# A change to a kernel

A Trainium2 kernel in raw Bass. Each change is traced through the code before it is run; then its result is given, and at the end why.

## The inputs

From the reference program:

~~~python
D_MODEL = 1024
BATCH = 1
SEQ = 256
DEPTH = 1
GDN_HEADS = 8
GDN_DK = 128
GDN_DV = 128
GDN_CONV = 4
GDN_CHUNK = 64
NSA_HEADS = 8
NSA_GROUPS = 2
NSA_DH = 128
CMP_BLOCK = 32
CMP_STRIDE = 16
CMP_HIDDEN = 256
SEL_BLOCK = 64
SEL_TOPN = 16
WINDOW = 512
NSA_Q_BLOCK = 32
FORCE_BONUS = 1000.0
REL_BUCKETS = 32
REL_MAX_DIST = 1024
FFN_HIDDEN = ((8 * D_MODEL + 3 * 256 - 1) // (3 * 256)) * 256
NORM_EPS = 1e-6
GDN_QK_W = GDN_HEADS * GDN_DK
GDN_V_W = GDN_HEADS * GDN_DV
NSA_W = NSA_HEADS * NSA_DH
NSA_KV_W = NSA_GROUPS * NSA_DH
IN_SPLITS = (GDN_QK_W, GDN_QK_W, GDN_V_W, GDN_V_W, GDN_HEADS, GDN_HEADS,
             NSA_W, 6 * NSA_KV_W, 3 * NSA_HEADS, 2 * D_MODEL)
IN_WIDTH = sum(IN_SPLITS)
kernel_name = "hybrid_gdn_nsa_gated_merge_swiglu"
_drawn_inputs = setup_inputs
def setup_inputs(seed: int = 0) -> dict:
    key = jax.random.key(seed)
    ks = jax.random.split(key, 21)
    L = DEPTH
    f32 = jnp.float32
    def nrm(k, shape, scale):
        return jax.random.normal(k, shape, f32) * scale
    dt = jnp.exp(jax.random.uniform(ks[5], (L, GDN_HEADS), f32, math.log(1e-3), math.log(1e-1)))
    return {
        "x": nrm(ks[0], (BATCH, SEQ, D_MODEL), 1.0),
        "norm1_w": 1.0 + nrm(ks[1], (L, D_MODEL), 0.02),
        "w_in": nrm(ks[2], (L, D_MODEL, IN_WIDTH), D_MODEL ** -0.5),
        "conv_w": nrm(ks[3], (L, GDN_CONV, 2 * GDN_QK_W + GDN_V_W), GDN_CONV ** -0.5),
        "a_log": jnp.log(jax.random.uniform(ks[4], (L, GDN_HEADS), f32, 1.0, 16.0)),
        "dt_bias": dt + jnp.log(-jnp.expm1(-dt)),
        "gdn_norm_w": 1.0 + nrm(ks[6], (L, GDN_DV), 0.02),
        "cmp_pe": nrm(ks[7], (L, 2, CMP_BLOCK, NSA_DH), 0.02),
        "cmp_w1": nrm(ks[8], (L, 2, CMP_BLOCK * NSA_DH, CMP_HIDDEN), (CMP_BLOCK * NSA_DH) ** -0.5),
        "cmp_w2": nrm(ks[9], (L, 2, CMP_HIDDEN, NSA_DH), CMP_HIDDEN ** -0.5),
        "q_norm_w": 1.0 + nrm(ks[10], (L, NSA_DH), 0.02),
        "k_norm_w": 1.0 + nrm(ks[11], (L, 3, NSA_DH), 0.02),
        "rel_bias": nrm(ks[12], (REL_BUCKETS, NSA_HEADS), 0.5),
        "w_proj_a": nrm(ks[13], (L, GDN_V_W, D_MODEL), GDN_V_W ** -0.5),
        "w_proj_b": nrm(ks[14], (L, NSA_W, D_MODEL), NSA_W ** -0.5),
        "w_out": nrm(ks[15], (L, D_MODEL, D_MODEL), D_MODEL ** -0.5),
        "norm2_w": 1.0 + nrm(ks[16], (L, D_MODEL), 0.02),
        "w_gate": nrm(ks[17], (L, D_MODEL, FFN_HIDDEN), D_MODEL ** -0.5),
        "w_up": nrm(ks[18], (L, D_MODEL, FFN_HIDDEN), D_MODEL ** -0.5),
        "w_down": nrm(ks[19], (L, FFN_HIDDEN, D_MODEL), FFN_HIDDEN ** -0.5),
    }
def setup_inputs(seed=0):
    import zlib
    import numpy as np
    out = dict(_drawn_inputs(seed))
    spreads = {}
    factors = {'norm1_w': 4.28,
     'gdn_norm_w': 8.0,
     'cmp_pe': 43.521,
     'q_norm_w': 8.0,
     'k_norm_w': 8.0,
     'norm2_w': 13.517,
     'rel_bias': 4.98}
    for name, (base, spread) in spreads.items():
        noise = np.random.default_rng([zlib.crc32(name.encode()), seed]).standard_normal(out[name].shape)
        drawn = base * np.exp(spread * noise) if base else spread * noise
        out[name] = jnp.asarray(drawn.astype(out[name].dtype))
    for name, factor in factors.items():
        out[name] = (out[name] * factor).astype(out[name].dtype)
    return out
~~~

## The kernel

This version passes the check below. Parts that the changes do not touch are left out, as marked.

~~~python
import math
from contextlib import ExitStack
import concourse.bass as bass
import numpy as np
from concourse import mybir
D_MODEL, SEQ = 1024, 256
HEADS, DH = 8, 128
GROUPS = 2
CMP_BLOCK, CMP_STRIDE, CMP_HIDDEN = 32, 16, 256
NCMP = SEQ // CMP_STRIDE - CMP_BLOCK // CMP_STRIDE + 1
CONV = 4
REL_BUCKETS, REL_MAX_DIST = 32, 1024
FFN = ((8 * D_MODEL + 3 * 256 - 1) // (3 * 256)) * 256
EPS = 1e-6
P = 128
TT = SEQ // P
KT = D_MODEL // P
CW = 256
LEVELS = int(math.log2(P))
NEG = -1e30
GQ, GK, GV, GZ = (i * D_MODEL for i in range(4))
GA = 4 * D_MODEL
NQ = GA + 2 * HEADS
NKV = NQ + D_MODEL
KV_W = GROUPS * DH
NGATE = NKV + 6 * KV_W
MGATE = NGATE + 3 * HEADS
NSMALL = 2 * HEADS + 3 * HEADS
ROW_N1, ROW_N2, ROW_GDN, ROW_QN, ROW_KN, ROW_PE = 0, KT, 2 * KT, 2 * KT + 1, 2 * KT + 2, 2 * KT + 5
# ... lines 30 to 37 stand in the diff
    out += [("wo", i) for i in range(4)]
    nf = FFN // P
    for j in range(nf // 2):
        out += [("gu", 2 * j), ("gu", 2 * j + 1)]
        if j >= 1:
            out += [("dn", j - 1)]
    out += [("dn", nf // 2 - 1)]
    return out
CHUNKS = weight_chunks()
AT = {k: n for n, k in enumerate(CHUNKS)}
TOKEN_MAJOR = ("ks", "vs", "kw", "vw", "wo")
NO_BANK = ("cmpk", "cmpv", "dn")
COPIED = ("gk", "gq", "gv", "nq", "ks", "vs", "kw", "vw", "kc", "vc")
UNSPLIT = ("cmpk", "cmpv")
BANK_USE, COPY_NO = {}, {}
for _n, (_k, _i) in enumerate(CHUNKS):
    if _k not in NO_BANK:
        BANK_USE[_n] = len(BANK_USE)
    if _k in COPIED:
        COPY_NO[_n] = len(COPY_NO)
BANK_USER = {u: n for n, u in BANK_USE.items()}
SPLIT = [n for n, (k, _) in enumerate(CHUNKS) if k not in UNSPLIT]
SPLIT_NO = {n: s for s, n in enumerate(SPLIT)}
LAST_OF_KIND = (("pb", 3), ("wo", 3))
SUB = 16
# ... lines 63 to 69 stand in the diff
NB = 4
GRING = 3
def stage_use(name, b):
    return NB * STAGES.index(name) + b
FIRST_STAGE_SLOT = AT["gv", 3] + 1
UNITS = [(h, t) for h in range(HEADS) for t in range(TT)]
FIRST_UNIT_SLOT = AT["gz", 1]
def slot_stages(n, half):
    if (n, half) == (AT["mga", 0], 1):
        return ["ot"]
    i = 2 * (n - FIRST_STAGE_SLOT) + half
    if BEFORE_SOLVE <= i < BEFORE_SOLVE + SOLVE_GAP:
        return []
    i -= SOLVE_GAP if i >= BEFORE_SOLVE else 0
# ... lines 84 to 94 stand in the diff
    i = 2 * (n - FIRST_UNIT_SLOT) + half
    return [i] if 0 <= i < len(UNITS) + 3 else []
def hybrid_block(nc, x, norm1_w, w_in, conv_w, a_log, dt_bias, gdn_norm_w, cmp_pe, cmp_w1, cmp_w2,
                 q_norm_w, k_norm_w, rel_bias, w_proj_a, w_proj_b, w_out, norm2_w, w_gate, w_up, w_down,
                 c_ident, c_upper, c_negmask, c_levels, c_onehot, c_rowvalid, c_flip, bias_rows, sub_a, sub_d, sub_dt, out):
    f32, f32r, i32, u8 = mybir.dt.float32, mybir.dt.float32r, mybir.dt.int32, mybir.dt.uint8
    ALU, ACT, AX = mybir.AluOpType, mybir.ActivationFunctionType, mybir.AxisListType
    ctx = ExitStack()
    with ctx:
        KB = 1024
        base = 16512
        cursor = [base]
        def at(name, addr, shape, dt=f32):
            return nc.alloc_sbuf_tensor_at(name, shape, dt, offset=addr)
        def take(nbytes):
            a = cursor[0]
# ... lines 111 to 116 left out
        raw = [own(f"raw{i}", [P, KT, CW]) for i in range(NRAW)]
        w_hi = [own(f"w_hi{i}", [P, KT, CW], f32r) for i in range(NSPL)]
        w_lo = [own(f"w_lo{i}", [P, KT, CW], f32r) for i in range(NSPL)]
# ... lines 120 to 124 left out
        sel4 = at("sel4", yb_at + 8 * KB, [P, 32])
# ... lines 126 to 152 left out
        kc = at("kc", z_at + 2 * KB, [NCMP, GROUPS, DH])
# ... lines 154 to 163 left out
        vs, vw = own("vs", [P, TT, GROUPS, DH]), own("vw", [P, TT, GROUPS, DH])
# ... lines 165 to 170 left out
        hid = at("hid", pt_at, [P, 2, 2, 32])
        hid_tok = at("hid_tok", pt_at + KB, [P, CW])
# ... lines 173 to 181 left out
        vc = at("vc", cursor[0] - KB, [NCMP, GROUPS, DH])
# ... lines 183 to 206 left out
        ps = [ctx.enter_context(nc.psum_tensor(f"ps{i}", [P, 512], f32)) for i in range(8)]
        stream_ps = ps[0:2]
        gdn_ps = ps[2:5]
        log_ps, pt_ps, pv_ps = ps[5], ps[6], ps[7]
        def sem(name):
            return ctx.enter_context(nc.semaphore(name))
# ... lines 213 to 216 left out
        half_done = sem("half_done")
# ... lines 218 to 220 left out
        flip_ps = [ps[2], ps[3], ps[4], ps[6]]
# ... lines 222 to 229 left out
        cols_ready, rk_ready, rq_ready, rn_ready = sem("cols_ready"), sem("rk_ready"), sem("rq_ready"), sem("rn_ready")
# ... lines 231 to 242 left out
        hid_raw, hid_mm, hid_th, hid_done, pc_s, pc_e = (sem(n) for n in ("hid_raw", "hid_mm", "hid_th", "hid_done", "pc_s", "pc_e"))
# ... lines 244 to 255 left out
        def wait_bank(eng, n):
# ... lines 257 to 259 left out
            kind, i = CHUNKS[m]
# ... lines 261 to 264 left out
            else:
                eng.wait_ge({"gz": zs_done, "pa": pa_done, "pb": pb_read, "wo": x1_done, "gu": gu_done}[kind], i + 1)
        def chunk_source(n):
            kind, i = CHUNKS[n]
            wide = lambda w, c: w.rearrange("(k p) n -> p k n", p=P)[:, :, c:c + CW]
            first = {"gk": GK, "gq": GQ, "gv": GV, "gz": GZ, "nq": NQ, "kc": NKV, "vc": NKV + KV_W, "ks": NKV + 2 * KV_W,
                     "vs": NKV + 3 * KV_W, "kw": NKV + 4 * KV_W, "vw": NKV + 5 * KV_W, "mga": MGATE, "mgb": MGATE + D_MODEL}
            if kind in first:
                return [(slice(0, CW), wide(w_in[0], first[kind] + i * CW))]
            if kind in ("pa", "pb", "wo"):
                return [(slice(0, CW), wide({"pa": w_proj_a, "pb": w_proj_b, "wo": w_out}[kind][0], i * CW))]
            if kind in ("cmpk", "cmpv"):
                w = cmp_w1[0, 0 if kind == "cmpk" else 1].rearrange("(j p) n -> p j n", p=P)
                return [(slice(0, CW), w[:, i * KT:(i + 1) * KT, :])]
            if kind == "gu":
                return [(slice(0, P), w_gate[0].rearrange("(k p) n -> p k n", p=P)[:, :, i * P:(i + 1) * P]),
                        (slice(P, CW), w_up[0].rearrange("(k p) n -> p k n", p=P)[:, :, i * P:(i + 1) * P])]
# ... lines 282 to 300 left out
        def _(sp):
            sp.dma_start(x_sb[:], x[0].rearrange("(t p) d -> p t d", p=P)).then_inc(x_in, 16)
            sp.dma_start(ident[:], c_ident).then_inc(ident_in, 16)
            def load_chunk(n):
                if n >= NRAW:
# ... lines 306 to 309 left out
                    else:
                        sp.wait_ge(half_done, 2 * m + 2)
# ... lines 312 to 324 left out
            for n in range(3, len(CHUNKS)):
# ... lines 326 to 382 left out
        def _(act):
            count = [0]
            def link(ins):
                count[0] += 1
                ins.then_inc(act_step, 1)
                act.wait_ge(act_step, count[0])
# ... lines 389 to 395 left out
            def split_hi(n):
# ... lines 397 to 400 left out
                if s >= NSPL:
                    act.wait_ge(half_done, 2 * SPLIT[s - NSPL] + 2)
                nc.scalar.activation(w_hi[s % NSPL][:], raw[n % NRAW][:], ACT.Copy).then_inc(hi_done, 1)
# ... lines 404 to 408 left out
            nc.scalar.activation(xn_sb[:, 1, :], x_sb[:, 1, :], ACT.Copy, scale=scol["x"][:, 5:6]).then_inc(xn_done, 1)
            act.wait_ge(raw_in[0], 16)
            nc.scalar.activation(w_hi[0][:, 0:KT // 2, :], raw[0][:, 0:KT // 2, :], ACT.Copy).then_inc(first_hi, 1)
            nc.scalar.activation(w_hi[0][:, KT // 2:, :], raw[0][:, KT // 2:, :], ACT.Copy).then_inc(hi_done, 1)
            for k in range(KT):
# ... lines 414 to 416 left out
                nc.scalar.activation(h_hi[:, k, :], ps[2 + k // 2][:, (k % 2) * SEQ:(k % 2 + 1) * SEQ], ACT.Copy,
                                     scale=cols_b[:, ROW_N1 + k:ROW_N1 + k + 1]).then_inc(h_hi_done, 1)
            def small_split():
                act.wait_ge(small_in, 32)
                nc.scalar.activation(wsm_hi[:], wsm[:], ACT.Copy).then_inc(pre_act, 1)
            def small_out():
                act.wait_ge(pre_pe, 4)
                nc.scalar.activation(small_ch[:], ps[7][0:NSMALL, 0:SEQ], ACT.Copy).then_inc(small_raw, 1)
            def small_gates():
# ... lines 426 to 430 left out
                nc.scalar.activation(col["beta"][:], small[:, :, HEADS:2 * HEADS].rearrange("p t h -> p h t"), ACT.Tanh, scale=0.5)
                nc.scalar.activation(gates[:], small[:, :, 2 * HEADS:], ACT.Tanh, scale=0.5).then_inc(pre_act, 1)
# ... lines 433 to 436 left out
            def evacuate(n):
                kind, i = CHUNKS[n]
# ... lines 439 to 442 left out
                act.wait_ge(half_done, 2 * n + 2)
                if kind in ("gk", "gq", "gv"):
# ... lines 445 to 449 left out
                    nc.scalar.activation(cin[k % 2][:, :, CONV - 1:CONV - 1 + SEQ], bank, ACT.Copy)
                    for a in range(2):
                        ins = nc.scalar.activation(cacc[k % 2][:, a, :], bank[:, a, :], ACT.Copy, scale=tap(k, a, CONV - 1))
                    ins.then_inc(copied, 1)
                elif kind == "gz":
# ... lines 455 to 458 left out
                    nc.scalar.activation(gate_t[:], bank, ACT.Tanh, scale=0.5).then_inc(zt, 1)
                elif kind == "nq":
                    nc.scalar.activation(nqT[:, 2 * i:2 * i + 2, :], bank, ACT.Copy).then_inc(copied, 1)
# ... lines 462 to 465 left out
                elif kind in ("ks", "kw"):
                    j = 0 if kind == "ks" else 1
                    nc.scalar.activation(key_tok[:, j, :, :].rearrange("p a d -> p (a d)"), stream_ps[u % 2][:], ACT.Copy).then_inc(copied, 1)
# ... lines 469 to 472 left out
                elif kind in ("vs", "vw"):
                    dst = vs if kind == "vs" else vw
                    nc.scalar.activation(dst[:].rearrange("p t g d -> p (t g d)"), stream_ps[u % 2][:], ACT.Copy).then_inc(copied, 1)
                elif kind in ("kc", "vc"):
                    j = 0 if kind == "kc" else 1
                    nc.scalar.activation(cmp_raw[:, j, :, :], bank, ACT.Copy).then_inc(copied, 1)
                elif kind in ("mga", "mgb"):
# ... lines 480 to 484 left out
                    nc.scalar.activation(gates_t[i % 2][:], bank, ACT.Tanh, scale=0.5).then_inc(mg_done, 1)
# ... lines 486 to 489 left out
            def evacuate_late(n):
                kind, i = CHUNKS[n]
                if kind == "wo":
                    act.wait_ge(x1_done, i + 1)
                    for t in range(TT):
                        c = slice(i * CW, (i + 1) * CW)
                        nc.scalar.activation(x1n[:, t, c], x1[:, t, c], ACT.Square, accum_out=xs[:, t, i:i + 1]).then_inc(xss, 1)
                elif kind == "pb":
                    act.wait_ge(mix_done, i + 1)
                    nc.scalar.activation(mix_hi[:, 2 * i:2 * i + 2, :], mix[:, 2 * i:2 * i + 2, :], ACT.Copy, scale=0.5).then_inc(mix_hi_done, 1)
                elif kind == "gu":
                    act.wait_ge(gu_done, i + 1)
                    if i >= 4:
                        act.wait_ge(half_done, 2 * AT["dn", (i - 4) // 2] + 1 + i % 2)
                    nc.scalar.activation(g_hi[i % 4][:], gu[i % 2][:], ACT.Copy).then_inc(g_hi_done, 1)
            def conv_step(k, part):
                if part == 0:
                    act.wait_ge(conv_acc, k + 1)
                    nc.scalar.activation(cth[k % 2][:], cacc[k % 2][:], ACT.Tanh, scale=0.5).then_inc(conv_th, 1)
# ... lines 509 to 514 left out
            def gdn(name):
                for b in range(NB):
# ... lines 517 to 522 left out
                    elif name in ("knT", "at") or name[0] in "XT":
# ... lines 524 to 526 left out
                        nc.scalar.activation(problems(dst, b)[:, :, c], b4[:, :, c], ACT.Copy).then_inc(done, 1)
                    elif name == "w0":
                        act.wait_ge(g_mm, u + 1)
                        link(nc.scalar.activation(problems(AXb, b)[:, 0:4:2, :], b4[:, 0:2, :], ACT.Copy))
                        nc.scalar.activation(problems(Db, b)[:, 1:4:2, :], b4[:, 2:4, :], ACT.Copy, scale=-1.0).then_inc(done, 1)
                    elif name == "v1":
                        act.wait_ge(g_mm, u + 1)
                        link(nc.scalar.activation(problems(AXb, b)[:, 1:4:2, :], b4[:, 0:2, :], ACT.Copy))
                        for hh in range(2):
                            h = 2 * b + hh
                            ins = nc.scalar.activation(problems(Db, b)[:, 2 * hh + 1, :], b4[:, 2 + hh, :], ACT.Copy,
                                                       scale=col["eg"][:, h, 1:2])
                            if hh == 0:
                                link(ins)
                            else:
                                ins.then_inc(done, 1)
                    elif name == "o1":
                        act.wait_ge(o_ready, b + 1)
                        for q in range(4):
                            ins = nc.scalar.activation(problems(kn, b)[:, q, :], problems(kT, b)[:, q, :], ACT.Square,
                                                       accum_out=pcol("ss", b)[:, q:q + 1]).then_inc(ss_ready, 1)
# ... lines 548 to 554 stand in the diff
                elif m == TURN_KC:
                    act.wait_ge(m_pe, m + 1)
                    nc.scalar.activation(kcT[:, :, 0:NCMP], log_ps[:, 0:32].rearrange("p (g c) -> p g c", g=GROUPS)[:, :, 0:NCMP],
                                         ACT.Copy, scale=wk[:, 0:1]).then_inc(m_out, 1)
                elif m == W2_V:
                    act.wait_ge(m_pe, m + 1)
                    nc.scalar.activation(vc[:].rearrange("p g d -> p (g d)"), log_ps[0:NCMP, 0:GROUPS * DH], ACT.Copy).then_inc(m_out, 1)
                elif m == LOGITS_C:
                    act.wait_ge(pc_s, 1)
                    nc.scalar.activation(pc[:], pc[:], ACT.Exp).then_inc(pc_e, 1)
                elif m >= TURN_PC:
                    act.wait_ge(m_pe, m + 1)
                    q = 4 * (m - TURN_PC)
# ... lines 568 to 574 stand in the diff
                    w = P * (t + 1)
                    act.wait_ge(s_done, i + 1)
                    for a in range(2):
                        nc.scalar.activation(sc[i % 3][:, a, 0:w], sc[i % 3][:, a, 0:w], ACT.Exp,
                                             bias=scol["nm"][:, 2 * (i % 3) + a:2 * (i % 3) + a + 1],
                                             accum_out=scol["se"][:, 2 * (i % 3) + a:2 * (i % 3) + a + 1]).then_inc(e_done, 1)
                if 2 <= i < len(UNITS) + 2:
                    j = i - 2
                    h, t = UNITS[j]
                    act.wait_ge(t_mm, j + 1)
                    if j >= 2:
                        act.wait_ge(v_mm, j - 1)
                    nb = 2 * (t + 1)
                    nc.scalar.activation(pt[j % 2][:, 0:nb, :], pt_ps[:].rearrange("p (a c) -> p a c", a=4)[:, 0:nb, :], ACT.Copy).then_inc(t_out, 1)
                if i >= 3:
                    j = i - 3
                    h, t = UNITS[j]
                    act.wait_ge(v_mm, j + 1)
                    nc.scalar.activation(nqT[:, h, t * P:(t + 1) * P], pv_ps[:, 0:P], ACT.Copy).then_inc(v_out, 1)
            def second_norm():
                for k in range(KT):
                    act.wait_ge(tr_ready, 4 + k // 2 + 1)
                    nc.scalar.activation(h_hi[:, k, :], ps[2 + k // 2][:, (k % 2) * SEQ:(k % 2 + 1) * SEQ], ACT.Copy,
                                         scale=cols_b[:, ROW_N2 + k:ROW_N2 + k + 1]).then_inc(h_hi_done, 1)
            for n in range(len(CHUNKS) + 1):
                kind, i = CHUNKS[n] if n < len(CHUNKS) else (None, 0)
                if n == 0:
                    split_hi(1)
                else:
# ... lines 604 to 606 left out
                    if CHUNKS[n - 1] in LAST_OF_KIND:
                        evacuate_late(n - 1)
                    if n == AT["gu", 0]:
                        second_norm()
                    if n + 1 < len(CHUNKS):
                        split_hi(n + 1)
                    if conv_phase:
                        evacuate(n - 1)
                    if CHUNKS[n - 1] not in LAST_OF_KIND:
                        evacuate_late(n - 1)
                for k in {FIRST_STAGE_SLOT: [n - 2, n - 1]}.get(n, [n - 2] if 2 <= n < FIRST_STAGE_SLOT else []):
                    conv_step(k, 0)
                    conv_step(k, 1)
                if n == 2:
                    small_split()
                if n == 3:
                    small_out()
                if n == 4:
                    small_gates()
                if n == 6:
                    decay_factors()
                if n == AT["mga", 1]:
                    act.wait_ge(zs_done, 4 + NB)
# ... lines 630 to 644 stand in the diff
                        unit(i)
                if n == AT["pa", 0]:
                    act.wait_ge(g_mm, NB * len(STAGES))
                    act.dma_start(x1[:], x[0].rearrange("(t p) d -> p t d", p=P)).then_inc(xres_in, 16)
                if n == AT["mgb", 0]:
                    act.wait_ge(v_out, len(UNITS))
                    for b in range(NB):
                        nc.scalar.activation(yb_hi[:, 2 * b:2 * b + 2, :], nqT[:, 2 * b:2 * b + 2, :], ACT.Copy).then_inc(yb_hi_done, 1)
        @block.vector
        def _(dve):
            count = [0]
            def link(ins):
                count[0] += 1
                ins.then_inc(dve_step, 1)
                dve.wait_ge(dve_step, count[0])
            def split_lo(n):
# ... lines 661 to 667 left out
            def rsqrt(y, xx, u, done=None):
                link(nc.vector.tensor_scalar(u.bitcast(i32), xx.bitcast(i32), 1, None, ALU.logical_shift_right))
                link(nc.vector.tensor_scalar(y.bitcast(i32), u.bitcast(i32), -1, 0x5F3759DF, ALU.mult, ALU.add))
                for k in range(3):
                    link(nc.vector.tensor_tensor(u, y, y, ALU.mult))
                    link(nc.vector.scalar_tensor_tensor(u, u, -0.5, xx, ALU.mult, ALU.mult))
                    last = nc.vector.scalar_tensor_tensor(y, u, 1.5, y, ALU.add, ALU.mult)
# ... lines 675 to 678 left out
            def normalise(src, dst, norms_before):
                dve.wait_ge(xss, norms_before + TT)
                link(nc.vector.tensor_scalar(scol["x"][:, 2:4], scol["x"][:, 0:2], 1.0 / D_MODEL, EPS, ALU.mult, ALU.add))
# ... lines 682 to 684 left out
            def h_low(before, row):
                for k in range(KT):
                    dve.wait_ge(h_hi_done, before + 2 * (k // 2) + 2)
                    nc.vector.scalar_tensor_tensor(h_lo[:, k, :], ps[2 + k // 2][:, (k % 2) * SEQ:(k % 2 + 1) * SEQ],
# ... lines 689 to 693 left out
            nc.vector.tensor_tensor_reduce(xn_sb[:, 1, :], x_sb[:, 1, :], x_sb[:, 1, :], 1.0, 0.0, ALU.mult, ALU.add,
                                           accum_out=scol["x"][:, 1:2]).then_inc(xss, 1)
            dve.wait_ge(xss, TT)
            link(nc.vector.tensor_scalar(scol["x"][:, 2:4], scol["x"][:, 0:2], 1.0 / D_MODEL, EPS, ALU.mult, ALU.add))
# ... lines 698 to 701 left out
            link(nc.vector.tensor_copy(cols_a[:], ps[7][:, 0:CONV * 24]))
            nc.vector.tensor_copy(cols_b[:], ps[7][:, P:P + NROWS]).then_inc(pre_dve, 1)
# ... lines 704 to 712 left out
            nc.vector.tensor_copy(bias_v[:], ps[6][0:HEADS, 0:384]).then_inc(pre_dve, 1)
# ... lines 714 to 716 left out
            def small_gates():
                dve.wait_ge(small_mm, 1)
                link(nc.vector.tensor_copy(small[:].rearrange("p t c -> p (t c)"), ps[7][:, 256:256 + TT * NSMALL]))
                dve.wait_ge(misc_in, 96)
                a = small[:, :, 0:HEADS].rearrange("p t h -> p h t")
                link(nc.vector.tensor_tensor(col["t1"][:], a, par[:, 1, :].unsqueeze(2).to_broadcast([P, HEADS, TT]), ALU.add))
# ... lines 723 to 726 left out
                link(nc.vector.tensor_tensor(col["t1"][:], col["t1"][:], col["t0"][:], ALU.add))
                link(nc.vector.scalar_tensor_tensor(col["g"][:], col["t1"][:], -1.0, par[:, 0, :].unsqueeze(2).to_broadcast([P, HEADS, TT]), ALU.mult, ALU.mult))
                link(nc.vector.tensor_scalar(col["beta"][:], col["beta"][:], 0.5, 0.5, ALU.mult, ALU.add))
                nc.vector.tensor_scalar(col["hbeta"][:], col["beta"][:], 0.5, None, ALU.mult)
                nc.vector.tensor_scalar(col["nbeta"][:], col["beta"][:], -1.0, None, ALU.mult)
                nc.vector.tensor_scalar(gates[:], gates[:], 0.5, 0.5, ALU.mult, ALU.add).then_inc(pre_dve, 1)
            def decay_factors():
                dve.wait_ge(pre_pe, 5)
                link(nc.vector.tensor_copy(col["gc"][:].rearrange("p h t -> p (h t)"), ps[7][:, 384:400]))
                nc.vector.tensor_tensor(col["gl"][:].rearrange("p h t -> p (h t)"), ps[7][:, 400:416],
# ... lines 737 to 739 left out
            def conv(k):
                dve.wait_ge(copied, k + 1)
                step = [0, 0]
                for j in range(CONV - 1):
                    for a in range(2):
# ... lines 745 to 747 left out
                        ins = nc.vector.scalar_tensor_tensor(acc, src[:, a, j:j + SEQ], tap(k, a, j), acc, ALU.mult, ALU.add)
# ... lines 749 to 754 left out
            def conv_finish(k):
# ... lines 756 to 758 left out
                nc.vector.scalar_tensor_tensor(dst, v(cth[k % 2]), 1.0, v(cacc[k % 2]), ALU.add, ALU.mult).then_inc(conv_done, 1)
            def inverse_norm(name, bank, scale, eps, after):
                f = lambda n: col[n][:].rearrange("p h t -> p (h t)")
                link(nc.vector.tensor_scalar(f("t1"), bank[:, 0:16], scale, eps, ALU.mult, ALU.add))
                rsqrt(f(name), f("t1"), f("t2"))
                return nc.vector.tensor_scalar(f(name), f(name), after, None, ALU.mult)
            def gdn(name):
                for b in range(NB):
# ... lines 767 to 772 left out
                    if name == "row":
                        for q in range(4):
                            ins = nc.vector.scalar_tensor_tensor(problems(ET, b)[:, q, :], b4[:, q, :], pcol("gc", b)[:, q:q + 1],
                                                                 negmask[:], ALU.subtract, ALU.add)
# ... lines 777 to 799 left out
                    elif name == "o1":
                        nc.vector.tensor_tensor(problems(kT, b)[:, 1:4:2, :], b4[:, 0:2, :], problems(Db, b)[:, 1:4:2, :],
                                                ALU.add).then_inc(done, 1)
# ... lines 803 to 805 left out
                        if b == NB - 1:
                            dve.wait_ge(ss_ready, 4 * NB)
                            f = lambda n: col[n][:].rearrange("p h t -> p (h t)")
                            link(nc.vector.tensor_scalar(f("t1"), f("ss"), 1.0 / DH, EPS, ALU.mult, ALU.add))
# ... lines 810 to 814 left out
            def solve_diagonal():
# ... lines 816 to 822 left out
                for r in (2, 3):
                    link(nc.vector.tensor_tensor(view(sub_x, 0, (r * r, 4), (r, r), (1, r)), view(sub_t, 0, four, (1, r), (SUB, r)),
                                                 view(sub_m, r * SUB, four, (0, r), (1, r)), ALU.mult))
                    link(nc.vector.tensor_reduce(view(sub_t, r * SUB, four, (1, r)), view(sub_x, 0, (r * r, 4), (r, r), (1, r)), AX.X, ALU.add))
                for n in (4, 8):
                    firsts = range(0, SUB, 2 * n)
                    low = lambda f: f * down + n * SUB
                    for left in (sub_m, sub_t):
# ... lines 831 to 836 left out
                        for j, f in enumerate(firsts):
                            ins = nc.vector.tensor_reduce(view(sub_t, low(f), (SUB, n), (1, n)), view(sub_x, j * n ** 3, (n * n, n), (n, n), (1, n)),
                                                          AX.X, ALU.add)
# ... lines 840 to 845 left out
            def keys(j):
                dve.wait_ge(key_in, 4 * j + 4)
                link(nc.vector.tensor_scalar(kr[:, 4 * j:4 * j + 4], ksum[:, 4 * j:4 * j + 4], 1.0 / DH, EPS, ALU.mult, ALU.add))
                rsqrt(scol["c"][:, 4 * j:4 * j + 4], kr[:, 4 * j:4 * j + 4], scol["d"][:, 0:4])
                nc.vector.tensor_tensor(key_tok[:, j, :, :], key_tok[:, j, :, :],
                                        scol["c"][:, 4 * j:4 * j + 4].unsqueeze(2).to_broadcast([P, 4, DH]), ALU.mult).then_inc(key_n, 1)
            def flatten(c):
                dve.wait_ge(copied, COPY_NO[AT["kc" if c == 0 else "vc", 0]] + 1)
                if c == 1:
                    dve.wait_ge(half_done, 2 * AT["cmpk", 3] + 2)
                else:
                    link(nc.vector.tensor_reduce(sel4[:], ident[:].rearrange("p (a m) -> p m a", m=32), AX.X, ALU.add))
                    link(nc.vector.memset(flat[:], 0.0))
                f = flat[:].rearrange("p j (g n) -> p j g n", g=GROUPS)
                for r in range(2):
                    for g in range(GROUPS):
                        src = cmp_raw[:, c, g, :].rearrange("p (n j) -> p j n", j=CMP_STRIDE)[:, :, r:r + NCMP]
                        e = cols_b[:, ROW_PE + c * CMP_BLOCK + r * 16:ROW_PE + c * CMP_BLOCK + (r + 1) * 16]
                        nc.vector.tensor_tensor(f[:, 16 * r:16 * r + 16, g, 0:NCMP], src, e.unsqueeze(2).to_broadcast([P, 16, NCMP]),
                                                ALU.add).then_inc(flat_done, 1)
# ... lines 866 to 872 stand in the diff
                    dve.wait_ge(m_pe, m + 1)
                    link(nc.vector.tensor_copy(kc[:].rearrange("p g d -> p (g d)"), log_ps[0:NCMP, 0:GROUPS * DH]))
                    for g in range(GROUPS):
                        link(nc.vector.tensor_tensor_reduce(sc[0][0:NCMP, 0, 0:DH], kc[:, g, :], kc[:, g, :], 1.0, 0.0, ALU.mult, ALU.add,
                                                            accum_out=scol["d"][0:NCMP, g:g + 1]))
                    link(nc.vector.tensor_scalar(scol["d"][0:NCMP, 2:4], scol["d"][0:NCMP, 0:2], 1.0 / DH, EPS, ALU.mult, ALU.add))
                    rsqrt(scol["d"][0:NCMP, 4:6], scol["d"][0:NCMP, 2:4], scol["d"][0:NCMP, 6:8])
                    nc.vector.tensor_tensor(kc[:], kc[:], scol["d"][0:NCMP, 4:6].unsqueeze(2).to_broadcast([NCMP, GROUPS, DH]), ALU.mult).then_inc(m_out, 1)
                elif m == LOGITS_C:
                    dve.wait_ge(m_pe, m + 1)
                    lg = log_ps[:, 0:HEADS * TT * 16].rearrange("p (h t n) -> p h t n", h=HEADS, t=TT)
                    link(nc.vector.memset(pc[:], NEG))
                    for t in range(TT):
                        k = NCMP if t else (P - CMP_BLOCK) // CMP_STRIDE + 1
                        first = P * (1 - t) + CMP_BLOCK - 1
                        link(nc.vector.tensor_tensor(pc[:, :, t, 0:k], lg[:, :, t, 0:k], col["rn"][:, :, t].unsqueeze(2).to_broadcast([P, HEADS, k]), ALU.mult))
                        link(nc.vector.tensor_tensor(pc[:, :, t, 0:k], pc[:, :, t, 0:k],
                                                     bias_g[:, :, first:first + CMP_STRIDE * (k - 1) + 1:CMP_STRIDE], ALU.add))
# ... lines 891 to 894 left out
                    link(nc.vector.tensor_reduce(pcs[:].rearrange("p h t -> p (h t)"), pc[:].rearrange("p h t n -> p (h t) n"), AX.X, ALU.add))
# ... lines 896 to 901 left out
            def unit(i):
                if i < len(UNITS):
# ... lines 904 to 911 left out
                    link(nc.vector.scalar_tensor_tensor(s, lg, col["rn"][:, h, t:t + 1], bg, ALU.mult, ALU.add))
# ... lines 913 to 924 left out
            def evacuate(n):
                kind, i = CHUNKS[n]
# ... lines 927 to 930 left out
                if kind == "gz":
                    dve.wait_ge(zt, i + 1)
                    nc.vector.scalar_tensor_tensor(zsT[:, 2 * i:2 * i + 2, :], gate_t[:], 1.0, bank, ALU.add, ALU.mult).then_inc(zs_done, 1)
                elif kind == "pa":
                    dve.wait_ge(mg_done, i + 1)
                    dve.wait_ge(half_done, 2 * n + 2)
                    nc.vector.scalar_tensor_tensor(mix[:, 2 * i:2 * i + 2, :], gates_t[i % 2][:], 1.0, bank, ALU.add, ALU.mult).then_inc(pa_done, 1)
                elif kind == "pb":
                    dve.wait_ge(mg_done, 4 + i + 1)
                    dve.wait_ge(half_done, 2 * n + 2)
                    nc.vector.scalar_tensor_tensor(pmix[:], gates_t[i % 2][:], 1.0, bank, ALU.add, ALU.mult).then_inc(pb_read, 1)
                elif kind == "wo":
                    dve.wait_ge(half_done, 2 * n + 2)
                    dve.wait_ge(xres_in, 16)
                    nc.vector.tensor_tensor(x1[:, :, i * CW:(i + 1) * CW], x1[:, :, i * CW:(i + 1) * CW], bank, ALU.add).then_inc(x1_done, 1)
# ... lines 946 to 950 left out
            def evacuate_late(n):
                kind, i = CHUNKS[n]
                if kind == "pb":
                    dve.wait_ge(pb_read, i + 1)
                    nc.vector.tensor_tensor(mix[:, 2 * i:2 * i + 2, :], mix[:, 2 * i:2 * i + 2, :], pmix[:], ALU.add).then_inc(mix_done, 1)
# ... lines 956 to 961 left out
            for n in range(len(CHUNKS) + 1):
                kind, _ = CHUNKS[n] if n < len(CHUNKS) else (None, 0)
                if n == 0:
                    split_lo(1)
                else:
                    if n > FIRST_STAGE_SLOT:
                        evacuate(n - 1)
                    if CHUNKS[n - 1] in LAST_OF_KIND:
                        evacuate_late(n - 1)
                    if n == AT["gu", 0]:
                        dve.wait_ge(xss, TT + 4 * TT)
                        link(nc.vector.tensor_reduce(scol["x"][:, 0:2], xs[:], AX.X, ALU.add))
                        normalise(x1, x1n, 4 * TT)
                        h_low(KT, ROW_N2)
                    if n + 1 < len(CHUNKS):
                        split_lo(n + 1)
                    if CHUNKS[n - 1] not in LAST_OF_KIND:
# ... lines 979 to 989 left out
                if n == AT["mga", 1]:
# ... lines 991 to 997 left out
                if n == 7:
                    dve.wait_ge(colsum, 4)
                    inverse_norm("rk", ps[5], 0.25, EPS, 0.5).then_inc(rk_ready, 1)
                    dve.wait_ge(rk_ready, 1)
                if n == 11:
                    dve.wait_ge(colsum, 8)
                    inverse_norm("rq", ps[6], 0.25, EPS, 0.5 * DH ** -0.5).then_inc(rq_ready, 1)
                    dve.wait_ge(rq_ready, 1)
                for half in range(2):
# ... lines 1007 to 1013 left out
                    if half == 1 and n - 1 in (AT["cmpk", 3], AT["cmpv", 3]):
                        hidden(0 if n - 1 == AT["cmpk", 3] else 1)
                    if half == 0:
                        if n == AT["cmpv", 0]:
                            dve.wait_ge(colsum, 12)
                            inverse_norm("rn", ps[7], 1.0 / DH, EPS, 1.0).then_inc(rn_ready, 1)
                            dve.wait_ge(rn_ready, 1)
                        if n == AT["ks", 0] + 1:
                            keys(0)
                        if n == AT["kw", 0] + 1:
                            keys(1)
                        if n == AT["kc", 0] + 1:
                            flatten(0)
                        if n == AT["cmpk", 3] + 1:
# ... lines 1028 to 1032 left out
                if n == AT["mgb", 0]:
# ... lines 1034 to 1036 left out
            for i in range(4):
                dve.wait_ge(half_done, 2 * len(CHUNKS))
                t, c = i // 2, i % 2
                nc.vector.tensor_tensor(out_sb[:, t, c * 512:(c + 1) * 512], x1[:, t, c * 512:(c + 1) * 512], ps[4 + i][:], ALU.add).then_inc(fin, 1)
        @block.tensor
        def _(pe):
# ... lines 1043 to 1049 left out
            def to_channels(src, before):
                pe.wait_ge(xn_done, before)
                for k in range(KT):
                    for t in range(TT):
                        o = (k % 2) * SEQ + t * P
                        last = transpose(ps[2 + k // 2][:, o:o + P], src[:, t, k * P:(k + 1) * P])
# ... lines 1056 to 1059 left out
            transpose(ps[7][:, 0:CONV * 24], rows_a[:], CONV * 24).then_inc(pre_pe, 1)
            transpose(ps[7][:, P:P + NROWS], rows_b[:], NROWS).then_inc(pre_pe, 1)
            to_channels(xn_sb, TT)
            pe.wait_ge(misc_in, 96)
            pe.matmul(ps[6][0:HEADS, 0:384], relb[:], onehot[:], start=True, stop=True).then_inc(pre_pe, 1)
            def small_columns():
                pe.wait_ge(pre_act, 1)
                pe.wait_ge(pre_dve, 4)
                for k in range(KT):
                    last = three(((wsm_hi, wsm_lo), (h_hi, h_lo)), ps[7][0:NSMALL, 0:SEQ],
                                 lambda a: a[:, k, :], lambda a: a[:, k, :], k == 0, k == KT - 1)
                last.then_inc(pre_pe, 1)
            def decay_columns():
# ... lines 1073 to 1075 left out
                for t in range(TT):
                    pe.matmul(ps[7][:, 384 + t:400:2], upper[:], col["g"][:, :, t], start=True, stop=True)
                    last = pe.matmul(ps[7][:, 400 + t:416:2], ones_sq[:], col["g"][:, :, t], start=True, stop=True)
                last.then_inc(pre_pe, 1)
            def half_chunk(n, half):
                kind, i = CHUNKS[n]
# ... lines 1082 to 1097 left out
                if n == AT["gu", 0] and half == 0:
                    to_channels(x1n, 2 * TT)
                if kind in ("cmpk", "cmpv"):
                    c = 0 if kind == "cmpk" else 1
                    if i == 0 and half == 0:
                        pe.wait_ge(flat_done, 4 * (c + 1))
                        if c == 1:
                            pe.wait_ge(hid_raw, 1)
                        else:
                            pe.wait_ge(rq_ready, 1)
                    for j in range(half * KT // 2, (half + 1) * KT // 2):
                        g = 32 * (j % 4)
                        last = pe.matmul(ps[6][g:g + 32, 0:CW], flat[:, i * KT + j, :], raw[n % NRAW][:, j, :],
                                         start=(i == 0 and j < 4), stop=(i == 3 and j >= 4))
                elif kind == "dn":
# ... lines 1113 to 1117 left out
                    for t in range(TT):
                        for c in range(2):
                            last = three(((gh, gl), (h2, l2)), ps[4 + 2 * t + c][:],
                                         lambda a: a[:, t * P:(t + 1) * P], lambda a: a[:, half, c * 512:(c + 1) * 512],
                                         tile_no == 0, tile_no == FFN // P - 1)
                else:
                    bank = stream_ps[BANK_USE[n] % 2][:, half * SEQ:(half + 1) * SEQ]
                    for k in range(KT):
                        if n in (0, AT["gu", 0]) and half == 0:
# ... lines 1127 to 1212 left out
                            mm(hh, p4(kn)[:, 2 * hh, :], p4(AXb)[:, 2 * hh, :])
                        for hh in range(2):
                            last = mm(2 + hh, p4(ET)[:, 2 * hh, :], p4(AXb)[:, 2 * hh, :])
                    elif name == "v1":
                        wait_use(pe, "s1", b)
                        for hh in range(2):
                            mm(hh, p4(DTb)[:, 2 * hh + 1, :], p4(vT)[:, 2 * hh + 1, :], True, False)
                            mm(hh, p4(Db)[:, 2 * hh + 1, :], p4(Db)[:, 2 * hh, :], False, True)
                        for hh in range(2):
                            last = mm(2 + hh, p4(qT)[:, 2 * hh + 1, :], p4(Db)[:, 2 * hh, :])
                    elif name == "o1":
                        wait_use(pe, "v1", b)
                        for hh in range(2):
                            last = mm(hh, p4(ET)[:, 2 * hh + 1, :], p4(AXb)[:, 2 * hh + 1, :])
                    last.then_inc(g_mm, 1)
            def misc(m):
# ... lines 1229 to 1235 stand in the diff
                elif m in (W2_K, W2_V):
                    c = 0 if m == W2_K else 1
                    pe.wait_ge(hid_done, c + 1)
                    if c == 0:
                        pe.wait_ge(rk_ready, 1)
                    for g in range(GROUPS):
                        for a in range(2):
                            last = pe.matmul(log_ps[0:NCMP, g * DH:(g + 1) * DH], hid[:, c, a, g * 16:g * 16 + NCMP], cmp2[:, c, a, :],
                                             start=(a == 0), stop=(a == 1))
                elif m == TURN_KC:
                    for g in range(GROUPS):
                        last = transpose(log_ps[:, g * 16:g * 16 + NCMP], kc[:, g, :], NCMP)
                elif m == LOGITS_C:
                    pe.wait_ge(copied, COPY_NO[AT["nq", 3]] + 1)
                    for h in range(HEADS):
# ... lines 1251 to 1253 left out
                else:
                    for q in range(4):
                        h, t = UNITS[4 * (m - TURN_PC) + q]
                        last = transpose(log_ps[0:NCMP, q * P:(q + 1) * P], pc[:, h, t, :])
                last.then_inc(m_pe, 1)
            def unit(i):
# ... lines 1260 to 1280 left out
                if i >= 3:
# ... lines 1282 to 1289 left out
                    pe.matmul(o, vc[0:kk, g, :], pcT[0:kk, j, :], start=True, stop=False)
                    for a, values in enumerate((vs, vw)):
# ... lines 1292 to 1294 left out
            for n in range(len(CHUNKS)):
                kind, _ = CHUNKS[n]
                for half in range(2):
                    last = half_chunk(n, half)
                    last.then_inc(half_done, 1)
                    if n == 3 and half == 0:
                        small_columns()
                    if n == 3 and half == 1:
                        pe.wait_ge(small_raw, 1)
                        for t in range(TT):
                            last = transpose(ps[7][:, 256 + t * NSMALL:256 + (t + 1) * NSMALL], small_ch[:, t * P:(t + 1) * P], NSMALL)
                        last.then_inc(small_mm, 1)
                    if n == 6 and half == 0:
                        decay_columns()
                    if n == 2 and half == 1:
                        pe.wait_ge(bias_in, 32)
                        for i in range(4):
                            pe.matmul(flip_ps[i][:], flip[:], bias_up[:, 2 * i:2 * i + 2, :].rearrange("p h c -> p (h c)"),
                                      start=True, stop=True).then_inc(bias_mm, 1)
                    if 3 <= n <= 10 and half == 0:
                        k = n - 3
# ... lines 1316 to 1333 stand in the diff
                    for m in slot_misc(n, half):
                        misc(m)
                    for i in slot_units(n, half):
                        unit(i)
def shape_constants():
    i = np.arange(P)
    ident = np.eye(P, dtype=np.float32)
    upper = (i[:, None] <= i[None, :]).astype(np.float32)
    negmask = np.where(i[:, None] <= i[None, :], 0.0, NEG).astype(np.float32)
    levels = np.zeros((P, 2 * LEVELS, P), np.float32)
    for l in range(LEVELS):
        s = 1 << l
        m = (i[:, None] // (2 * s) == i[None, :] // (2 * s)) & (i[:, None] // s % 2 == 1) & (i[None, :] // s % 2 == 0)
        levels[:, l, :] = m
        levels[:, LEVELS + l, :] = m.T
# ... lines 1349 to 1375 left out
~~~

## The check

Each version is built for the chip and then run in the instruction-level simulator with its race detector on. The run must end, and the outputs must be finite and agree with the reference within bounds. A version can fail by a data race, a semaphore race, a deadlock, NaN or inf, wrong values, a read of memory that it has not written, or a refusal by the build. The simulator fills memory that was never written with NaN and refuses most reads of bytes that still belong to an earlier tile.

## Change 1, to the kernel above

~~~diff
--- before.py
+++ after.py
@@ -30,8 +30,10 @@
 NROWS = ROW_PE + 2 * CMP_BLOCK
 def weight_chunks():
     out = [("gk", i) for i in range(4)] + [("gq", i) for i in range(4)] + [("gv", i) for i in range(4)]
-    out += [("kc", 0), ("vc", 0)] + [("cmpk", i) for i in range(4)] + [("nq", i) for i in range(4)]
-    out += [("ks", 0)] + [("cmpv", i) for i in range(4)] + [("vs", 0), ("kw", 0), ("vw", 0)] + [("gz", i) for i in range(4)]
+    out += [("kc", 0), ("vc", 0)]
+    for i in range(4):
+        out += [("nq", i), ("cmpk", i)]
+    out += [("ks", 0), ("cmpv", 0), ("kw", 0), ("cmpv", 1), ("cmpv", 2), ("vs", 0), ("cmpv", 3), ("vw", 0)] + [("gz", i) for i in range(4)]
     out += [("mga", 0), ("mga", 1), ("pa", 0), ("mga", 2), ("pa", 1), ("mga", 3), ("pa", 2), ("pa", 3)]
     for i in range(4):
         out += [("mgb", i), ("pb", i)]
@@ -63,7 +65,7 @@
 NSUB = P // SUB
 FIRST_LEVEL = int(math.log2(SUB))
 STAGES = ["row", "kt", "vt", "knT", "gram", "kq", "m1t", "at"]
-BEFORE_SOLVE, SOLVE_AFTER, SOLVE_GAP = len(STAGES), 5, 13
+BEFORE_SOLVE, SOLVE_AFTER, SOLVE_GAP = len(STAGES), 6, 18
 for _l in range(FIRST_LEVEL, LEVELS):
     STAGES += [f"X{_l}"] + ([f"Y{_l}", f"T{_l}"] if _l < LEVELS - 1 else [f"Z{_l}"])
 STAGES += ["w0", "s1", "v1", "o1", "ot"]
@@ -84,11 +86,11 @@
     return [STAGES[i]] if 0 <= i < len(STAGES) - 1 else []
 def slot_solves(n, half):
     return 2 * (n - FIRST_STAGE_SLOT) + half == BEFORE_SOLVE + SOLVE_AFTER
-W2_K, TURN_KC, LOGITS_C, TURN_PC, W2_V, TURN_KS, TURN_KW = 0, 1, 2, 3, 7, 8, 9
-MISC_SLOTS = {W2_K: (AT["nq", 1], 0), TURN_KC: (AT["nq", 2], 0), LOGITS_C: (AT["cmpv", 1], 1),
-              TURN_PC: (AT["vs", 0], 1), TURN_PC + 1: (AT["kw", 0], 0), TURN_PC + 2: (AT["kw", 0], 1), TURN_PC + 3: (AT["vw", 0], 0),
-              W2_V: (AT["vw", 0], 1),
-              TURN_KS: (AT["gz", 0], 0), TURN_KW: (AT["gz", 0], 1)}
+W2_K, TURN_KC, TURN_KS, LOGITS_C, TURN_KW, TURN_PC, W2_V = 0, 1, 2, 3, 4, 5, 9
+MISC_SLOTS = {W2_K: (AT["cmpv", 0], 1), TURN_KC: (AT["kw", 0], 1), TURN_KS: (AT["cmpv", 1], 0), LOGITS_C: (AT["cmpv", 1], 1),
+              TURN_KW: (AT["vs", 0], 0),
+              TURN_PC: (AT["vw", 0], 0), TURN_PC + 1: (AT["vw", 0], 1), TURN_PC + 2: (AT["gz", 0], 0), TURN_PC + 3: (AT["gz", 0], 1),
+              W2_V: (AT["gz", 0], 1)}
 def slot_misc(n, half):
     return [m for m, where in MISC_SLOTS.items() if where == (n, half)]
 def slot_units(n, half):
@@ -548,7 +550,7 @@
             def misc(m):
                 if m in (TURN_KS, TURN_KW):
                     act.wait_ge(m_pe, m + 1)
-                    j = m - TURN_KS
+                    j = 0 if m == TURN_KS else 1
                     dst = (ksT, kwT)[j][:].rearrange("p g (t c) -> p t g c", t=TT)
                     nc.scalar.activation(dst, log_ps[:].rearrange("p (t g c) -> p t g c", t=TT, g=GROUPS), ACT.Copy,
                                          scale=wk[:, 1 + j:2 + j]).then_inc(m_out, 1)
@@ -568,7 +570,7 @@
                     nc.scalar.activation(pcT[:, q:q + 4, :], log_ps[0:NCMP, :].rearrange("p (a c) -> p a c", a=4), ACT.Copy).then_inc(m_out, 1)
             def hidden(c):
                 act.wait_ge(hid_mm, c + 1)
-                nc.scalar.activation(hid[:, c, :, :].rearrange("p a m -> p (a m)"), ps[7][:, 0:64], ACT.Tanh, scale=0.5).then_inc(hid_th, 1)
+                nc.scalar.activation(hid[:, c, :, :].rearrange("p a m -> p (a m)"), ps[7][:, 64:128], ACT.Tanh, scale=0.5).then_inc(hid_th, 1)
             def unit(i):
                 if i < len(UNITS):
                     h, t = UNITS[i]
@@ -630,15 +632,13 @@
                     for b in range(NB):
                         nc.scalar.activation(ya_hi[:, 2 * b:2 * b + 2, :], zsT[:, 2 * b:2 * b + 2, :], ACT.Copy).then_inc(ya_hi_done, 1)
                 for half in range(2):
+                    if n - 1 in (AT["cmpk", 3], AT["cmpv", 3]) and half == 0:
+                        act.wait_ge(half_done, 2 * n)
+                        nc.scalar.activation(hid_tok[:], ps[6][:, 0:CW], ACT.Copy).then_inc(hid_raw, 1)
                     for name in slot_stages(n, half):
                         gdn(name)
-                    if n - 1 in (AT["cmpk", 3], AT["cmpv", 3]):
-                        c = 0 if n - 1 == AT["cmpk", 3] else 1
-                        if half == 0:
-                            act.wait_ge(half_done, 2 * n)
-                            nc.scalar.activation(hid_tok[:], ps[6][:, 0:CW], ACT.Copy).then_inc(hid_raw, 1)
-                        else:
-                            hidden(c)
+                    if n - 1 in (AT["cmpk", 3], AT["cmpv", 3]) and half == 1:
+                        hidden(0 if n - 1 == AT["cmpk", 3] else 1)
                     for m in slot_misc(n, half):
                         misc(m)
                     for i in slot_units(n, half):
@@ -866,7 +866,7 @@
             def hidden(c):
                 dve.wait_ge(hid_th, c + 1)
                 f = hid[:, c, :, :].rearrange("p a m -> p (a m)")
-                link(nc.vector.scalar_tensor_tensor(f, f, 1.0, ps[7][:, 0:64], ALU.add, ALU.mult))
+                link(nc.vector.scalar_tensor_tensor(f, f, 1.0, ps[7][:, 64:128], ALU.add, ALU.mult))
                 nc.vector.tensor_scalar(hid[:, c, :, :], hid[:, c, :, :], 0.5, None, ALU.mult).then_inc(hid_done, 1)
             def misc(m):
                 if m == W2_K:
@@ -1229,7 +1229,7 @@
                 if m >= 1:
                     pe.wait_ge(m_out, m)
                 if m in (TURN_KS, TURN_KW):
-                    j = m - TURN_KS
+                    j = 0 if m == TURN_KS else 1
                     pe.wait_ge(key_n, j + 1)
                     for q in range(4):
                         last = transpose(log_ps[:, q * P:(q + 1) * P], key_tok[:, j, q, :])
@@ -1316,18 +1316,16 @@
                         if k == 4:
                             pe.wait_ge(bias_done, 4)
                         column_sums(csq[k % 2], ps[5] if k < 4 else ps[6], 4 * (k % 4), conv_sq, k + 1)
-                    if AT["nq", 0] + 1 <= n <= AT["nq", 3] + 1 and half == 1:
-                        k = n - AT["nq", 0] - 1
-                        if k == 0:
-                            pe.wait_ge(hid_done, 1)
+                    if CHUNKS[n - 1][0] == "nq" and half == 1:
+                        k = CHUNKS[n - 1][1]
                         column_sums(nsq, ps[7], 4 * k, nq_sq, k + 1)
                     if half == 0 and n - 1 in (AT["cmpk", 3], AT["cmpv", 3]):
                         c = 0 if n - 1 == AT["cmpk", 3] else 1
                         if c == 1:
-                            pe.wait_ge(rn_ready, 1)
+                            pe.wait_ge(hid_done, 1)
                         pe.wait_ge(hid_raw, c + 1)
                         for a in range(2):
-                            last = pe.matmul(ps[7][:, a * 32:(a + 1) * 32], hid_tok[:, a * P:(a + 1) * P], sel4[:], start=True, stop=True)
+                            last = pe.matmul(ps[7][:, 64 + a * 32:64 + (a + 1) * 32], hid_tok[:, a * P:(a + 1) * P], sel4[:], start=True, stop=True)
                         last.then_inc(hid_mm, 1)
                     for name in slot_stages(n, half):
                         gdn(name)
~~~

### Trace

1. Hunks in order.
 - `weight_chunks`: interleaves `nq`/`cmpk`, and spreads `cmpv` among `kw`, `vs`, `vw`. This alters `AT`, `BANK_USE`, `COPY_NO`, `SPLIT`.
 - `SOLVE_AFTER, SOLVE_GAP`: 5, 13 become 6, 18.
 - Misc turns renumbered and re-slotted: `m_pe`, `m_out`, `log_ps` (ps5).
 - ACT `misc`: `j` no longer computed by subtraction.
 - ACT `hidden`: reads ps7 columns 64:128.
 - ACT main loop: `hid_tok` copy moved ahead of `gdn`.
 - DVE `hidden`: ps7 columns 64:128.
 - PE `misc`: `j` likewise.
 - PE main loop: column sums follow the `nq` chunks; the `hid_done` wait is dropped there; `rn_ready` is replaced by `hid_done`; the hidden matmul writes 64:128.

2. Slot numbers. gk/gq/gv are 0-11, kc 12, vc 13; nq 14, 16, 18, 20; cmpk 15, 17, 19, 21; ks 22; cmpv 23, 25, 26, 28; kw 24; vs 27; vw 29; gz 30-33; mga0 34. The number of chunks is unchanged. `COPY_NO`: kc 12, vc 13, nq 14-17, ks 18, kw 19, vs 20, vw 21. ACT increments `copied` in chunk order, so the derived counts hold: LOGITS_C waits for 18, which is nq3.

3. Stages. `FIRST_STAGE_SLOT` = 12. The first eight stages take i = 0..7 (slots 12-15). The solve is at i = 14, slot 19 half 0. The gap is 8..25. X4 is at i = 26 (25 h0), Y4 25 h1, T4 26 h0, X5 26 h1, Y5 and T5 27, X6 and Z6 28, w0 and s1 29, v1 and o1 30. "ot" stays at mga0 half 1, slot 34. Units begin at slot 31, after o1. The lines that carry the solve's transfers are left out.

4. Could ps6 be disturbed while cmpk is spread over slots 15-21? The accumulation has `start=(i == 0 and j < 4)` in each of four quadrants. The zero region on trn2 is bank × quadrant, by the Trainium skill's PSUM page, so the four groups do not clear one another. The nq matmuls between them go to `stream_ps`, and stages to ps2-4. The earlier rq sums in ps6 are read by DVE at slot 11; cmpk0 has `pe.wait_ge(rq_ready, 1)`. For cmpv (23-28), cmpv0 waits `hid_raw` 1, the copy of ps6. `pt_ps` use comes with units, after PE's `hid_raw` 2 wait at slot 29. ps6 is clean.

5. ps7 is now shared by column sums (0:16) and hidden (64:128). The first column sums run at 15 h1 without the old `hid_done` wait. Does DVE's read of `ps7[:, 384:400]` in `decay_factors` precede them? It is at slot 6 on DVE, before the linked chain that ends in `rq_ready` at slot 11, and PE waited for that at 15 h0. Ordered.

6. Hidden c = 0 at slot 22 h0 writes 64:128 with single start/stop matmuls. The finished sums in 0:16 lie outside it, and clearing has-written bits leaves data alone. ACT reads at 22 h1 after `hid_mm`, and DVE `hidden` after `hid_th`. DVE's rn read of 0:16 follows at slot 23 on the same engine. No ACT access to ps7 remains open then, and PE has none before slot 29. So no collision between two engines.

7. At slot 29 PE writes 64:128 for c = 1, and its `rn_ready` wait is gone. Is DVE's rn read (slot 23) ordered before it? PE issued TURN_KW at slot 27 with `pe.wait_ge(m_out, m)`, m = 4. That count needs LOGITS_C, which DVE handles at 25 h1, after `dve.wait_ge(rn_ready, 1)`. LOGITS_C's own `m_out` increment is among lines left out, but ACT's branch for it increments only `pc_e`, and m_out could not otherwise reach 4. Thus the removed wait is covered. The later `pv_ps` writes (unit 3, slot 32 h1) come after W2_V's `hid_done` 2 wait.

8. Misc numbering. PE order is 0 at 23 h1, 1 at 24 h1, 2 at 25 h0, 3 at 25 h1, 4 at 27 h0, 5 and 6 at 29, 7 at 30 h0, 8 then 9 at 30 h1 by dictionary order. Ascending, so each `m_out >= m` is reachable and each `m_pe >= m + 1` matches. On ACT `elif m >= TURN_PC` sees only 5..8: KS/KW (2, 4), KC, W2_V (9) and LOGITS_C are caught above; q = 0, 4, 8, 12. PE's final else also sees only 5..8. `j` for TURN_KW would have been 2 by subtraction; the new line gives 1.

9. Producers. W2_K needs hid_done 1 (slot 22 h1). TURN_KS needs key_n 1: `keys(0)` at slot 23. TURN_KW needs `keys(1)` at kw + 1 = 25. LOGITS_C needs kcT (turn 1) and rn (slot 23). `scol["d"]` is shared by `keys` and W2_K, now keys(0), W2_K, keys(1) on DVE; the last op of `keys` reads only `scol["c"]`, and W2_K's last op reads columns 4:6, which keys(1) does not write.

10. Deadlock at slot 29 h0: PE waits `hid_raw` 2 before stage w0, and ACT's w0 waits `g_mm`. With the old place of the copy, behind `gdn`, that would be a cycle; the copy now stands first and waits only `half_done` 58, which is chunk 28 complete. At half 1, `hidden(1)` follows gdn on ACT; PE has already issued hid_mm, and nothing PE does at 29 h1 waits on hid_done. At slot 22 there are no stages. `flatten(1)`, if it is the left-out body at cmpk3 + 1, waits half_done 44, already due by then.

11. Late W2_V and TURN_PC at 30 h1 against gz0's evacuation at 31, if their operands share the zsT area where `kc` lives: ACT waits m_pe 10 in slot 30 before issuing `zt`, and DVE waits `zt`. Ordered. `hid` at `pt_at` is read by PE at 30 h1; ACT writes `pt` after `t_mm`, incremented later on in-order matmuls. `hid_tok` c = 1 is written after ACT waited hid_mm 1.

12. `CHUNKS[n - 1]` at n = 0 is a `dn`, so no stray column sum; the sums run at 15, 17, 19, 21 with k = 0..3, colsum 12 before slot 23.

13. Unseen: the unit's wait on `m_out` (whether by a turn name), and the addresses of ksT, kwT and key_tok, which are now written at slots 23-27 while stages run to slot 30. If any shared stage storage, values would be spoiled; the printed lines do not show it.

14. Weighing: no printed line gives a fault. The riskiest new access is the ps7 write at slot 29 without `rn_ready`, closed by `pe.wait_ge(m_out, m)` for TURN_KW. The remaining risk is overlapped storage or a unit wait in unseen lines. A pass is forecast.

Verdict before the run: it passes the check (chance of passing: 75 in 100).

### Result

The version passed the check. It also gave the right result on a Trainium2 chip.

## Why change 1 passed

A near version deadlocked:

~~~text
DeadlockException: Deadlock detected!
simulate(): machine quiescent with 39 timeline(s) still parked — deadlock:
  core 0 I-2133: parked on SemWait { wait: SyncWait { sync_type: semaphore, id: 145, ant_name: Some("g_mm"), wait_mode: sem_ge_imm, wait_value: Some(69), wait_reg: None }, receive_overhead_ns: 7 }
  core 0 I-283: parked on SemWait { wait: SyncWait { sync_type: semaphore, id: 103, ant_name: Some("hi_done"), wait_mode: sem_ge_imm, wait_value: Some(24), wait_reg: None }, receive_overhead_ns: 0 }
[cut]
~~~

From that version to this one:

~~~diff
--- before.py
+++ after.py
@@ -633,13 +633,11 @@
                         nc.scalar.activation(ya_hi[:, 2 * b:2 * b + 2, :], zsT[:, 2 * b:2 * b + 2, :], ACT.Copy).then_inc(ya_hi_done, 1)
                 for half in range(2):
+                    if n - 1 in (AT["cmpk", 3], AT["cmpv", 3]) and half == 0:
+                        act.wait_ge(half_done, 2 * n)
+                        nc.scalar.activation(hid_tok[:], ps[6][:, 0:CW], ACT.Copy).then_inc(hid_raw, 1)
                     for name in slot_stages(n, half):
                         gdn(name)
-                    if n - 1 in (AT["cmpk", 3], AT["cmpv", 3]):
-                        c = 0 if n - 1 == AT["cmpk", 3] else 1
-                        if half == 0:
-                            act.wait_ge(half_done, 2 * n)
-                            nc.scalar.activation(hid_tok[:], ps[6][:, 0:CW], ACT.Copy).then_inc(hid_raw, 1)
-                        else:
-                            hidden(c)
+                    if n - 1 in (AT["cmpk", 3], AT["cmpv", 3]) and half == 1:
+                        hidden(0 if n - 1 == AT["cmpk", 3] else 1)
                     for m in slot_misc(n, half):
                         misc(m)
~~~

The easiest break was slot 29, the first after `cmpv` 3 (chunk 28). With `SOLVE_GAP` 18, stage w0 (index 16) lands at i = 34, which is 29 half 0. There PE runs `pe.wait_ge(hid_raw, c + 1)`, that is 2, before its w0 matmuls. ACT's w0 runs `act.wait_ge(g_mm, u + 1)`, 65 for b = 0. The change puts the `hid_tok` copy, which raises `hid_raw`, ahead of `gdn(name)`; it needs only `half_done` 58, already due.

The near version has the copy behind `gdn`: ACT waits for PE's w0 and PE waits for ACT's copy. Its message fits. `g_mm` 69 is s1, b = 0 (index 17), so s1's first matmuls never finished, as they could not with PE held before w0; the waiter is likely DVE, one stage past w0. `hi_done` 24 is the split of chunk 31 (32 chunks less 8 unsplit), which ACT issues in slot 30, so ACT did not get past that split; a stop in slot 29 fits. The pair itself is not in the printed lines.

In the kernel before the change the same order stood, but slot 27 half 0 held s1 (i = 30, gap 13); ACT prints no s1 branch there, likely why it was safe.

The deciding rule is program order on one engine: its waits block its later instructions.

The trace in hindsight. Step 10 decided it: it set PE's `hid_raw` 2 against ACT's w0 `g_mm` wait, and the near version's deadlock bears that out. Steps 3, 7 and 9 rest partly on left-out lines: the solve's transfers, the `m_out` increment for `LOGITS_C`, DVE's misc calls. Step 10 flags the `flatten(1)` body as unseen. The pass settles in the simulator the doubts of step 13, the unit's wait on `m_out` and the storage of `ksT`, `kwT` and `key_tok`; the right result reported from the chip agrees.

To carry over. When a change to a slot schedule moves a stage onto a slot where two engines already hand off data, list each engine's waits in program order at that slot and check that the increment one waits for is not queued behind a wait on something the other issues only after its own wait.
